# A change to a kernel

A Trainium2 kernel in Tile. Each change is traced through the code before it is run; then its result is given, and at the end why.

## The inputs

From the reference program:

~~~python
D_MODEL = 2048
BATCH = 1
SEQ = 256
DEPTH = 2
N_MIXERS = 2
N_SSD_LAYERS = (DEPTH + 1) // 2
N_FOX_LAYERS = DEPTH // 2
EPS = 1e-6
SSD_EXPAND = 2
SSD_D_INNER = SSD_EXPAND * D_MODEL
SSD_HEAD_DIM = 64
SSD_N_HEADS = SSD_D_INNER // SSD_HEAD_DIM
SSD_N_GROUPS = 8
SSD_HEADS_PER_GROUP = SSD_N_HEADS // SSD_N_GROUPS
SSD_D_STATE = 128
SSD_CONV_K = 4
SSD_CHUNK = 128
SSD_CONV_DIM = SSD_D_INNER + 2 * SSD_N_GROUPS * SSD_D_STATE
SSD_IN_DIM = SSD_D_INNER + SSD_CONV_DIM + SSD_N_HEADS
FOX_N_HEADS = 16
FOX_HEAD_DIM = 128
FOX_WIDTH = FOX_N_HEADS * FOX_HEAD_DIM
FOX_IN_DIM = 3 * FOX_WIDTH + FOX_N_HEADS
FOX_Q_BLOCK = 128
FFN_HIDDEN = int(math.ceil(8 * D_MODEL / 3 / 256) * 256)
PLE_DIM = 256
kernel_name = "hybrid_ssd_fox_sandwich_ple"
~~~

The reference program's inputs, by name, type and shape:

~~~text
x: float32 [1, 256, 2048]
p: float32 [2, 1, 256, 256]
norm_mix_pre: float32 [2, 2048]
norm_mix_post: float32 [2, 2048]
norm_ffn_pre: float32 [2, 2048]
norm_ffn_post: float32 [2, 2048]
ssd_w_in: float32 [1, 2048, 10304]
ssd_conv_w: float32 [1, 4, 6144]
ssd_conv_b: float32 [1, 6144]
ssd_dt_bias: float32 [1, 64]
ssd_a_log: float32 [1, 64]
ssd_d: float32 [1, 64]
ssd_norm_w: float32 [1, 4096]
ssd_w_out: float32 [1, 4096, 2048]
fox_w_in: float32 [1, 2048, 6160]
fox_b_f: float32 [1, 16]
fox_w_out: float32 [1, 2048, 2048]
ffn_w_gate: float32 [2, 2048, 5632]
ffn_w_up: float32 [2, 2048, 5632]
ffn_w_down: float32 [2, 5632, 2048]
ple_w_proj: float32 [2, 256, 2048]
ple_norm: float32 [2, 2048]
ple_w_gate: float32 [2, 2048, 2048]
~~~

## The kernel

This version passes the check below. Parts that the changes do not touch are left out, as marked.

~~~python
from collections import deque
from contextlib import ExitStack, nullcontext
import concourse.bass as bass
import concourse.tile as tile
from concourse import mybir
F32 = mybir.dt.float32
F32R = mybir.dt.float32r
AF = mybir.ActivationFunctionType
ALU = mybir.AluOpType
AX = mybir.AxisListType
PSUM = bass.MemoryType.PSUM
P = 128
T = 256
D = 2048
NCH = D // P
EPS = 1e-6
DIN = 4096
NH = 64
NG = 8
HID = 5632
NHID = HID // P
HALF = NHID // 2
FH = 16
PLE = 256
SW = 1024
LOOK = 2
RAWB = 6
SCRATCH = 8192
WB = 4
FOXS = 128 ** -0.5
FILL_A = 2
FILL_B = 5
PRE_A = 1
TAIL_STAGES = 2
PACED = 2
EARLY = 4
HELD = 6
WARM = 10
TAIL_WIDE = 2
GAP_L = 48
GAP_X = 24
GAP_A = 56
LOW_X = 308
ROOM_X = 576
SHIFT_L = 4
ROOM_L = 64
STEP_V = 512
SHIFT_V = 36
_VEC = {}
_NV = 0
for _n, _w in (
    ("mix_pre0", 16), ("mix_pre1", 16), ("mix_post0", 16), ("mix_post1", 16),
    ("ffn_pre0", 16), ("ffn_pre1", 16), ("ffn_post0", 16), ("ffn_post1", 16),
    ("ssd_norm", 32), ("ssd_d", 32),
    ("conv_b", 48), ("conv_w0", 48), ("conv_w1", 48), ("conv_w2", 48), ("conv_w3", 48),
    ("ple0", 16), ("ple1", 16), ("dt_bias", 1), ("a_log", 1),
):
    _VEC[_n] = _NV
    _NV += _w
def tile_trunk(ctx, tc, a, out):
    nc = tc.nc
    mult, add, sub, mx_, mn_ = ALU.mult, ALU.add, ALU.subtract, ALU.max, ALU.min
    V, A, G, PE = nc.vector, nc.scalar, nc.gpsimd, nc.tensor
    def pool(stack, name, bufs=1, **kw):
        return stack.enter_context(tc.tile_pool(name=name, bufs=bufs, **kw))
    cp = pool(ctx, "cp")
    wp = pool(ctx, "wp")
    whp = pool(ctx, "whp")
    gap_l = pool(ctx, "gap_l")
    wlp = pool(ctx, "wlp")
    hp = pool(ctx, "hp")
    gap_x = pool(ctx, "gap_x")
    xp = pool(ctx, "xp")
    ev = pool(ctx, "ev", bufs=2)
    gap = pool(ctx, "gap")
    psa = pool(ctx, "psa", bufs=6, space=PSUM)
    psm = pool(ctx, "psm", bufs=2, space=PSUM)
    rp = pool(ctx, "rp", space=bass.MemoryType.DRAM)
    cnt = [0]
    def nm(s):
        cnt[0] += 1
        return f"{s}_{cnt[0]}"
    vec = cp.tile([P, _NV], F32, name="vec")
    cst = cp.tile([P, 768], F32, name="cst")
    ident, tri3, nstril, bigm = cst[:, 0:128], cst[:, 128:512], cst[:, 512:640], cst[:, 640:768]
    identr = cp.tile([P, P], F32R, name="identr")
    ones = cp.tile([P, P], F32, name="ones")
    mhalf = cp.tile([P, 2], F32, name="mhalf")
    def halves(pool_, **kw):
        t = pool_.tile([P, ROOM_X], F32R, **kw)
        return bass.AP(t.tensor, t.offset, [list(t.ap[0]), [LOW_X, 2], [1, T]])
    slot = iter(range(1 << 20))
    def newx(c=None):
        c = next(slot) % NCH if c is None else c
        return halves(xp, tag=f"x{c}", name=nm("x"))
    def col(name, c=0, n=P):
        o = _VEC[name] + c
        return vec[:n, o:o + 1]
    plan = []
    def spec(K, W, c0, n, r0=0):
        plan.append((K, [(W, c0 * P, n * P)], r0))
    win, fin = a["ssd_in"], a["fox_in"]
    def spec_split(K, W, sizes, r0=0):
        c = 0
        for n in sizes:
            spec(K, W, c, n, r0)
            c += n
    GU = (6, 4, 4, 4, 4)
# ... lines 109 to 133 left out
    VW = (412, 412, 412, 412, 416)
    VC = [sum(VW[:u]) for u in range(6)]
# ... lines 136 to 142 left out
    stages = []
    for K, cols, r0 in plan:
        n = sum(c[2] for c in cols)
        k = 0
        while k < K:
            kc = min(SW // n, K - k)
            stages.append((cols, r0 + k * P, kc, n))
            k += kc
    emitted = []
    taken = [0]
    low, turn, turn_a = [None], [], [None]
    low_a, took, lag, pe_turn, lastp = [None], [None], [[], []], [None], [None]
    unit_i = [0]
    bg = deque()
    def after(ins):
        return nullcontext() if ins is None else tc.issue_after(ins.ins)
    def emit_stage(a_ins=None, v_ins=None):
        i = len(emitted)
        cols, r, kc, n = stages[i]
        step = n if n % P == 0 else STEP_V
        def view(t, o=0):
            return t[:, o:o + kc * step].rearrange("p (c n) -> p c n", n=step)[:, :, :n]
        raw = wp.tile([P, SW], F32, tag="raw", name=f"raw{i}", bufs=RAWB)
        o = 0
        for W, c0, w in cols:
            nc.sync.dma_start(
                out=view(raw)[:, :, o:o + w],
                in_=W[r:r + kc * P, c0:c0 + w].rearrange("(c p) n -> p c n", p=P))
            o += w
        wh = whp.tile([P, SW], F32R, tag="wh", name=f"wh{i}", bufs=WB)
        wl = wlp.tile([P, SW + ROOM_L], F32R, tag="wl", name=f"wl{i}", bufs=WB)
        raw, wh = view(raw), view(wh)
        wl = view(wl, SHIFT_L + (0 if step == n else SHIFT_V))
        if a_ins is None:
            a_ins, turn_a[0] = turn_a[0], None
        with ExitStack() as order:
            for ins in [a_ins] + lag[0]:
                order.enter_context(after(ins))
            lag[:] = [lag[1], []]
            low_a[0] = A.copy(out=wh, in_=raw)
        with ExitStack() as order:
            for ins in [v_ins] + turn:
                order.enter_context(after(ins))
            turn.clear()
            low[0] = V.tensor_tensor(out=wl, in0=raw, in1=wh.bitcast(F32), op=sub)
        emitted.append((wh, wl, kc))
    def next_stage(look=LOOK):
        i = taken[0]
        taken[0] += 1
        while len(emitted) < len(stages) and len(emitted) <= i + look:
            emit_stage()
        return emitted[i]
    def drain():
        while bg:
            bg.popleft()()
    def unit(rhs, evac, tok=False, pre=None, pops=1, late=(), merge=1, look=LOOK):
        K, cols, _ = plan[unit_i[0]]
        n = sum(c[2] for c in cols)
        unit_i[0] += 1
        nt = 2 if tok else n // P
        if nt == 6:
            merge = TAIL_WIDE
        accs = [psa.tile([P, 512], F32, tag="acc", name=nm("acc")) for _ in range(nt)]
        k0 = 0
        done = 0
        held = []
        while k0 < K:
            wh, wl, kc = next_stage(look if k0 < PACED else LOOK)
            if late and k0 + kc == K:
                late[0]()
            while pre is not None and done < min(k0 + kc + 2, K):
                pre(done)
                done += 1
            held.append((wh, wl, kc, k0))
            k0 += kc
            if K - merge * kc < k0 < K:
                continue
            ordered = nt == 6 and len(held) > 1 and pre is None
            p0, pe_turn[0] = pe_turn[0], None
            with after(p0):
                p = None
                for t in range(nt):
                    with after(p if ordered else None):
                        for wh, wl, kc, kb in held:
                            for c in range(kc):
                                k = kb + c
                                x = rhs(k)
                                st, sp = k == 0, k == K - 1
                                if tok:
                                    xh = x[:, 0, t * P:(t + 1) * P]
                                    o = accs[t][:, :n]
                                    PE.matmul(o, lhsT=xh, rhs=wh[:, c, :], start=st, stop=False)
                                    PE.matmul(o, lhsT=xh, rhs=wl[:, c, :], start=False, stop=False)
                                    last = PE.matmul(o, lhsT=x[:, 1, t * P:(t + 1) * P], rhs=wh[:, c, :],
                                              start=False, stop=sp)
                                else:
                                    o, w = accs[t][:, :T], wh[:, c, t * P:(t + 1) * P]
                                    PE.matmul(o, lhsT=w, rhs=x[:, 0, :], start=st, stop=False)
                                    PE.matmul(o, lhsT=w, rhs=x[:, 1, :], start=False, stop=False)
                                    last = PE.matmul(o, lhsT=wl[:, c, t * P:(t + 1) * P], rhs=x[:, 0, :],
                                              start=False, stop=sp)
                    p = last
            lastp[0] = p
            for _ in range(pops * len(held)):
                if bg:
                    bg.popleft()()
            held = []
        if late:
            late[1]()
        for t in range(nt):
            took[0] = None
            evac(t, accs[t])
            if nt == 6 and t < 2 and took[0] is not None:
                turn_a[0] = took[0][0]
                turn.append(took[0][1])
    mark, dmark, last_v = [None], [None], [None]
    def tmp(tag, shape=(P, T), dt=F32, bufs=2):
        return ev.tile(list(shape), dt, tag=tag, name=nm(tag), bufs=bufs)
    def misc():
        return psm.tile([P, 512], F32, tag="mi", name=nm("mi"))
    def gather(acc, o):
        took[0] = (A.copy(out=o, in_=acc[:, :T]), None)
    def gather_with(acc, o, other, op=mult):
        took[0] = (None, V.tensor_tensor(out=o, in0=acc[:, :T], in1=other, op=op))
    def split(src, dst, w=None):
        if w is None:
            mark[0] = A.copy(out=dst[:, 0, :], in_=src)
            return V.tensor_tensor(out=dst[:, 1, :], in0=src, in1=dst.bitcast(F32)[:, 0, :], op=sub)
        else:
            mark[0] = A.activation(dst[:, 0, :], src, AF.Copy, scale=w)
            return V.scalar_tensor_tensor(out=dst[:, 1, :], in0=src, scalar=w,
                                   in1=dst.bitcast(F32)[:, 0, :], op0=mult, op1=sub)
    def placed(src, dst):
        with tc.issue_after(low_a[0].ins):
            A.copy(out=dst[:, 0, :], in_=src)
        with tc.issue_after(low[0].ins):
            return V.tensor_tensor(out=dst[:, 1, :], in0=src, in1=dst.bitcast(F32)[:, 0, :], op=sub)
    def sumsq(acc, src, first):
        if first:
            return A.activation(acc, src, AF.Square)
        else:
            sq = tmp("sq", bufs=4)
            mark[0] = r = A.activation(sq, src, AF.Square)
            last_v[0] = V.tensor_tensor(out=acc, in0=acc, in1=sq, op=add)
            return r
    def sums_of(acc, src, cs, by=(2,) * 8):
        cs = list(cs)
        return [lambda cc=[cs.pop(0) for _ in range(n)]: [paced_sum(acc, src[i], i == 0)
                                                          for i in cc] for n in by]
    def paced_sum(acc, src, first):
        lag[1].append(paced(sumsq, acc, src, first))
    def joined(first, rest, hold=False):
        with after(lastp[0]):
            ins = first()
        with tc.issue_after(ins.ins):
            for f in rest:
                ins = f()
                if hold:
                    tc.keep_in_program_order(ins)
        if hold:
            pe_turn[0] = ins
    def paced(f, *args):
        with tc.issue_after(low[0].ins):
            r = f(*args)
        turn.append(last_v[0])
        return r
    def rstd_small(acc, n, woven=False, eps=None, eps_of=None):
# ... lines 310 to 318 left out
        if eps is None:
            dmark[0] = V.tensor_scalar(out=ms, in0=ps[:, :2], scalar1=1.0 / n, scalar2=EPS,
                                       op0=mult, op1=add)
        else:
            dmark[0] = V.scalar_tensor_tensor(out=ms, in0=ps[:, :2], scalar=1.0 / n, in1=eps,
                                              op0=mult, op1=add)
        if eps_of is not None:
            dmark[0] = V.tensor_scalar(out=eps_of, in0=ms, scalar1=EPS, scalar2=None, op0=mult)
        rs = tmp("rs", (P, 2), bufs=3)
        G.tensor_tensor(out=rs, in0=ms, in1=mhalf, op=ALU.pow)
        return rs
    def rstd_wide(rs, o):
        rr = [tmp("rh", (P, 2), F32R), tmp("rl", (P, 2), F32R)]
        V.tensor_copy(out=rr[0], in_=rs)
        dmark[0] = V.tensor_tensor(out=rr[1], in0=rs, in1=rr[0].bitcast(F32), op=sub)
        ps = misc()
        for j in range(2):
# ... lines 336 to 339 left out
        if o is not None:
            mark[0] = A.copy(out=o, in_=ps[:, :T])
        return ps[:, :T]
    def sent(rs, woven):
        d = rp.tile([2 * P], F32, tag="rsd", name=nm("rsd"), bufs=2)
        G.dma_start(out=d.rearrange("(p j) -> p j" if woven else "(j p) -> p j", j=2), in_=rs)
        return d
    def fetched(d, o):
        with after(low_a[0]):
            A.dma_start(out=o, in_=d.partition_broadcast(P))
    def log1p_exp_neg_abs(v, new):
        ab = new()
        V.scalar_tensor_tensor(out=ab, in0=v, scalar=-1.0, in1=v, op0=mult, op1=mx_)
        e = new()
        A.activation(e, ab, AF.Exp, scale=-1.0)
        d = ab
        V.tensor_scalar(out=d, in0=e, scalar1=2.0, scalar2=None, op0=add)
        r = new()
        V.reciprocal(out=r, in_=d)
        s = new()
        V.tensor_tensor(out=s, in0=e, in1=r, op=mult)
        q = r
        V.tensor_tensor(out=q, in0=s, in1=s, op=mult)
        pl = ab
        V.tensor_scalar(out=pl, in0=q, scalar1=1.0 / 13, scalar2=None, op0=mult)
        for k in (11, 9, 7, 5, 3):
            V.scalar_tensor_tensor(out=pl, in0=pl, scalar=1.0 / k, in1=q, op0=add, op1=mult)
        o = e
        V.scalar_tensor_tensor(out=o, in0=pl, scalar=1.0, in1=s, op0=add, op1=mult)
        return o
    hx = [hp.tile([P, T + (NCH if c == 0 else 24 if c == NCH - 1 else 0)], F32, name=f"h{c}")
          for c in range(NCH)]
    h = [t[:, :T] for t in hx]
    warm = cp.tile([P, 2], F32, name="warm")
    V.memset(ones, 1.0)
    V.memset(mhalf, -0.5)
    for g_, n_ in ((gap_l, GAP_L), (gap_x, GAP_X), (gap, GAP_A)):
        G.memset(g_.tile([P, n_], F32, name=nm("gap")), 0.0)
    A.activation(warm, mhalf, AF.Exp)
    def load_x(c):
        nc.sync.dma_start(out=h[c], in_=a["xT"][c * P:(c + 1) * P, :])
    A.dma_start(out=hx[0][:, :T + NCH], in_=a["x0"])
    x00 = newx()
    V.tensor_scalar(out=x00[:, 0, :], in0=h[0], scalar1=hx[0][:, T:T + 1], scalar2=None, op0=mult)
    lo0 = V.scalar_tensor_tensor(out=x00[:, 1, :], in0=h[0], scalar=hx[0][:, T:T + 1],
                                 in1=x00.bitcast(F32)[:, 0, :], op0=mult, op1=sub)
    for c in range(3):
        emit_stage(None, None if c else lo0)
        load_x(c + 1)
    wps = misc()
    for _ in range(WARM):
        PE.matmul(wps[:, :P], lhsT=ones, rhs=ones, start=True, stop=True)
    rwide = cp.tile([P, T], F32, name="rwide")
    rwide2 = cp.tile([P, T], F32, name="rwide2")
    ssb = cp.tile([P, T], F32, name="ssb")
    eps_f = cp.tile([P, 2], F32, name="eps_f")
    ssp = cp.tile([P, T], F32, name="ssp")
    rpe = cp.tile([P, T], F32, name="rpe")
    def noop():
        pass
    pts, lo_done, held_pp = [], set(), []
    def load_p(i, mp, pr):
        for c in range(2):
            G.dma_start(out=pr[c], in_=a[f"pT{i}"][c * P:(c + 1) * P, :])
        pts.clear()
        def part(c):
            t = halves(mp, tag=f"psp{c}", name=f"psp{i}_{c}")
            placed(pr[c], t)
            pts.append(t)
        bg.extend((noop, noop, noop, lambda: part(0), lambda: part(1)))
    def filler(pp, us):
        st = [None]
        def tile_(u, t):
            if t == 0:
                unit_i[0] += 1
                st[0] = next_stage(1 if u % 2 == 0 else 0)
            wh, wl, kc = st[0]
            acc = psa.tile([P, 512], F32, tag="acc", name=nm("acc"))
            for c in range(2):
                x = pts[c]
                w = wh[:, c, t * P:(t + 1) * P]
                ins = PE.matmul(acc[:, :T], lhsT=w, rhs=x[:, 0, :], start=c == 0, stop=False)
                if c == 0:
                    tc.keep_in_program_order(ins)
                PE.matmul(acc[:, :T], lhsT=w, rhs=x[:, 1, :], start=False, stop=False)
                PE.matmul(acc[:, :T], lhsT=wl[:, c, t * P:(t + 1) * P], rhs=x[:, 0, :],
                          start=False, stop=c == 1)
            e = lambda: A.copy(out=pp[4 * u + t], in_=acc[:, :T])
            if 4 * (u - us[0]) + t < HELD:
                e()
# ... lines 430 to 432 left out
    def post_norm(fill, eps=None):
        for f in fill[:FILL_A]:
            f()
        rs = rstd_small(ssb, D, eps=eps)
        for _ in range(PRE_A):
            emit_stage(mark[0], dmark[0])
        for f in fill[FILL_A:FILL_B]:
            f()
        ps = rstd_wide(rs, None)
        for f in fill[FILL_B:]:
            f()
        return ps
    def late_ssp(pp, c):
        if c:
            paced_sum(ssp, pp[c], False)
        else:
            sumsq(ssp, pp[c], True)
    def mk_update(new, m, wpost, wpre, xs, r0):
        prev = [None]
        ts = {}
        def chain(f, on=True):
            if prev[0] is None or not on:
                prev[0] = f()
            else:
                with tc.issue_after(prev[0].ins):
                    prev[0] = f()
        def scaled(c):
            ts[c] = new()
            return V.scalar_tensor_tensor(out=ts[c], in0=m[c], scalar=col(wpost, c),
                                          in1=rwide if c else r0, op0=mult, op1=mult)
        def high(c):
            chain(lambda: V.tensor_tensor(out=h[c], in0=h[c], in1=ts[c], op=add))
            x = xs[c][:, 0, :]
            if wpre is None:
                mark[0] = A.copy(out=x, in_=h[c])
            else:
                mark[0] = A.activation(x, h[c], AF.Copy, scale=col(wpre, c))
        def low_(c):
            x, xh = xs[c][:, 1, :], xs[c].bitcast(F32)[:, 0, :]
            if wpre is None:
                return V.tensor_tensor(out=x, in0=h[c], in1=xh, op=sub)
            return V.scalar_tensor_tensor(out=x, in0=h[c], scalar=col(wpre, c), in1=xh,
                                          op0=mult, op1=sub)
        def up(c):
            if c == 0:
                chain(lambda: scaled(0))
                A.copy(out=rwide, in_=r0)
                high(0)
                chain(lambda: scaled(1))
            hi = mark[0]
            if c:
                with tc.issue_after(low[0].ins):
                    chain(lambda: low_(c))
            else:
# ... lines 487 to 500 left out
    def mk_r():
        r = []
        def f1():
            r.append(rstd_small(ssb, D))
        def f2():
            rstd_wide(r[0], rwide)
            V.tensor_scalar(out=rwide2, in0=rwide, scalar1=0.5, scalar2=None, op0=mult)
        return f1, f2
    def mk_r_paced():
        r = []
        def f1():
            with after(low[0]):
                r.append(rstd_small(ssb, D, eps_of=eps_f))
            turn.append(dmark[0])
        def f2():
            with after(low[0]):
                r.append(rstd_wide(r[0], None))
            turn.append(dmark[0])
        def f3():
            with after(low_a[0]):
                lag[1].append(A.copy(out=rwide, in_=r[1]))
            def halved():
                last_v[0] = V.tensor_scalar(out=rwide2, in0=rwide, scalar1=0.5, scalar2=None,
                                            op0=mult)
            paced(halved)
        return f1, f2, noop, f3
    def out_units(sizes, rhs, m_of, pre=None):
        c0 = 0
        for u, n in enumerate(sizes):
            last = u == len(sizes) - 1
            def e(t, acc, c0=c0, last=last):
                c = c0 + t
                m = m_of()
                if last:
                    sumsq(ssb, acc[:, :T], False)
                    V.tensor_copy(out=m[c], in_=acc[:, :T])
                else:
                    gather(acc, m[c])
                    sumsq(ssb, m[c], c == 0)
            unit(rhs, e, pre=pre if u == 0 else None, merge=TAIL_STAGES if last else 1)
            c0 += n
    def tail(i, mpx, m, pp, mk_next):
        xs = [newx() for _ in range(NCH)]
        r0 = post_norm(filler(pp, (0, 1)))
        with ExitStack() as st:
            ap_ = pool(st, f"act{i}", bufs=HALF)
            sgs = []
            def new_sg():
                return ap_.tile([P, T], F32, tag="sg", name=nm("sg"), bufs=6)
            first = [True]
            def silu_a(sg, acc=None):
                if acc is None:
                    last_v[0] = V.tensor_tensor(out=sg, in0=sg, in1=rwide2, op=mult)
                else:
                    gather_with(acc, sg, rwide2)
                th = tmp("th")
                mark[0] = A.activation(th, sg, AF.Tanh)
                return th
            def silu_b(sg, th):
                last_v[0] = V.scalar_tensor_tensor(out=sg, in0=th, scalar=1.0, in1=sg,
                                                   op0=add, op1=mult)
            def ev_g(t, acc):
                sg = new_sg()
                sgs.append(sg)
                if first[0]:
                    gather(acc, sg)
                else:
                    silu_b(sg, silu_a(sg, acc))
            def late_norm():
                bg.extend(sums_of(ssb, h, range(NCH), (4, 4, 4, 4)))
                bg.extend(mk_r_paced())
                ths = {}
                def step(j):
                    if j:
                        paced(silu_b, sgs[j - 1], ths[j - 1])
                    if j < len(sgs):
                        ths[j] = paced(silu_a, sgs[j])
                        lag[1].append(mark[0])
                for j in range(len(sgs) + 1):
                    bg.append(lambda j=j: step(j))
            for half in range(2):
                acts = [halves(ap_, tag="a", name=nm("a")) for _ in range(HALF)]
                c0 = 0
                for n in (GU if half == 0 else GU[::-1]):
# ... lines 585 to 589 left out
                    if begun:
                        late_norm()
                    def ev_u(t, acc, c0=c0, acts=acts, begun=begun):
                        if begun and t == 0:
                            drain()
                            bg.append(noop)
                            for c in range(8):
                                bg.append(lambda c=c: late_ssp(pp, c))
                        up = tmp("g0")
                        gather_with(acc, up, sgs[t])
                        split(up, acts[c0 + t])
# ... lines 601 to 604 left out
                    def e2(t, acc, u=u, half=half):
                        c = u * 4 + t
                        if half == 0:
                            gather(acc, m[c])
                        elif u == 3:
                            V.tensor_tensor(out=m[c], in0=m[c], in1=acc[:, :T], op=add)
                            sumsq(ssb, m[c], False)
                        else:
                            gather_with(acc, m[c], m[c], add)
                            sumsq(ssb, m[c], c == 0)
# ... lines 615 to 619 left out
        pp.extend(pp_.tile([P, T], F32, name=f"ppb{i}_{c}") for c in range(8, NCH))
# ... lines 621 to 624 left out
        def ssp_of(*cs):
            def f():
                for c in cs:
                    paced_sum(ssp, pp[c], False)
            return f
        def pe_small():
            r_pe.append(rstd_small(ssp, D))
            turn.append(dmark[0])
        def pe_wide():
            rstd_wide(r_pe[0], rpe)
        def tanh_(c, src):
            A.activation(ths[c], src, AF.Tanh, scale=0.5)
        def gated(c):
            last_v[0] = V.scalar_tensor_tensor(out=pp[c], in0=ths[c], scalar=1.0, in1=pp[c],
                                               op0=add, op1=mult)
        def normed(c):
            last_v[0] = V.scalar_tensor_tensor(out=pp[c], in0=pp[c], scalar=col(f"ple{i}", c),
                                               in1=rpe, op0=mult, op1=mult)
        def final(c):
            last_v[0] = V.tensor_tensor(out=h[c], in0=h[c], in1=pp[c], op=add)
            if next_xs is None:
                nc.sync.dma_start(out=out[c * P:(c + 1) * P, :], in_=h[c])
            else:
                A.activation(next_xs[c][:, 0, :], h[c], AF.Copy, scale=col("mix_pre1", c))
        def t1(*cs):
            def f():
                for c in cs:
                    ths[c] = gz[c]
                    tanh_(c, gz[c])
            return f
        def t2(*cs):
            return lambda: [paced(gated, c) for c in cs]
        def t3(*cs):
            return lambda: [(paced(normed, c), paced(final, c)) for c in cs]
        def t4(*cs):
            def f():
                for c in cs:
                    x = next_xs[c]
                    def lo(x=x, c=c):
                        last_v[0] = V.scalar_tensor_tensor(
                            out=x[:, 1, :], in0=h[c], scalar=col("mix_pre1", c),
                            in1=x.bitcast(F32)[:, 0, :], op0=mult, op1=sub)
                    paced(lo)
                    lo_done.add(c)
            return f
        def r(*cs):
            return lambda: [paced(normed, c) for c in cs]
        def d(*cs):
            return lambda: [(paced(gated, c), paced(final, c)) for c in cs]
        def seq(*fs):
            return lambda: [f() for f in fs]
# ... lines 676 to 692 left out
        def e3(t, acc, c0):
            c = c0 + t
            gz[c] = pn.tile([P, T], F32, tag="gz", name=nm("gz"), bufs=11)
            gather(acc, gz[c])
        def e3_last(t, acc, c0):
            c = c0 + t
            if t == 0 and next_xs is None:
                drain()
            ths[c] = tmp("th")
            tanh_(c, acc[:, :T])
            if next_xs is None:
                gated(c)
                final(c)
        c0 = 0
        pn = pool(mpx, f"pn{i}", side="right")
        for u, (n, todo) in enumerate(zip(OUT0, (pops0, pops1, pops2, pops3))):
            last = u == len(OUT0) - 1
            up = None
            if u == 0:
                up = mk_update(lambda: pn.tile([P, T], F32, tag="gz", name=nm("pn"), bufs=11), m,
                               f"ffn_post{i}", None, xs2, r0)
            bg.extend(todo)
            unit(lambda k: xs2[k],
                 lambda t, acc, c0=c0, last=last: (e3_last if last else e3)(t, acc, c0),
                 pre=up, look=LOOK if u else 0,
                 merge=TAIL_STAGES if last else 1)
            c0 += n
        bg.extend(after_)
        return next_xs
    xs0 = [x00] + [newx() for _ in range(NCH - 1)]
    wdt = []
    def prep0(c):
        if 2 < c < NCH - 1:
            load_x(c + 1)
        if c == 11:
            nc.sync.dma_start(out=vec, in_=a["vec"])
        if c == 8:
            nc.sync.dma_start(out=cst, in_=a["cst"])
        if c == 12:
            A.copy(out=identr, in_=ident)
        if c == 10:
            nc.sync.dma_start(out=wdt[0], in_=a["w_dt"])
        if c:
            split(h[c], xs0[c], hx[0][:, T + c:T + c + 1])
        sumsq(ssb, h[c], c == 0)
    with ExitStack() as ys:
        yp = pool(ys, "yp", side="right")
        y = [yp.tile([P, T], F32, name=f"y{c}") for c in range(32)]
        with ExitStack() as st:
            sp = pool(st, "sp")
            dp = pool(st, "dp", space=bass.MemoryType.DRAM)
            acd = dp.tile([NH, T], F32, name="acd")
            dtk = rpe.rearrange("p (a n) -> p a n", n=NH)
            bias3 = sp.tile([P, 3, NH], F32, name="bias3")
            cbm = [sp.tile([P, 384], F32, name=f"cbm{g}") for g in range(NG)]
            s2s = ExitStack()
            s2 = pool(s2s, "s2")
            dtT, adT, acT = (s2.tile([NH, T], F32, name=n) for n in ("dtT", "adT", "acT"))
            nega = s2.tile([NH, 1], F32, name="nega")
            bT = [s2.tile([P, T], F32, name=f"bT{g}") for g in range(NG)]
            wdt.append(s2.tile([P, NCH * NH], F32, name="wdt"))
            z00 = y[31]
            def dt_scaled():
                w3 = wdt[0].rearrange("p (c n) -> p c n", n=NH)
                with after(low[0]):
                    turn.append(V.tensor_tensor(
                        out=w3, in0=w3,
                        in1=hx[0][:, T:T + NCH].unsqueeze(2).broadcast_to((P, NCH, NH)),
                        op=mult))
            later_dt = []
            def dt_tasks():
# ... lines 764 to 766 left out
                def dtm():
                    def mm(c):
                        j = c % 2
                        return PE.matmul(ps[j * NH:(j + 1) * NH, :T], lhsT=w3[:, c, :], rhs=h[c],
                                         start=c < 2, stop=c >= NCH - 2)
                    joined(lambda: mm(0), [lambda c=c: mm(c) for c in range(1, NCH)])
                def dt0():
                    vo = wdt[0][:NH, :T]
                    A.copy(out=vo, in_=ps[NH:, :T])
                    V.tensor_tensor(out=v, in0=ps[:NH, :T], in1=vo, op=add)
                    V.tensor_tensor(out=v, in0=v, in1=rwide[:NH], op=mult)
                    V.tensor_scalar(out=v, in0=v, scalar1=col("dt_bias", 0, NH), scalar2=None,
                                    op0=add)
                    l1p = log1p_exp_neg_abs(
                        v, lambda: s2.tile([P, T], F32, tag="ct", name=nm("lg"), bufs=4)[:NH])
                    V.tensor_scalar(out=v, in0=v, scalar1=0.0, scalar2=None, op0=mx_)
                    V.scalar_tensor_tensor(out=dtT, in0=l1p, scalar=2.0, in1=v, op0=mult, op1=add)
                    A.activation(nega, col("a_log", 0, NH), AF.Exp)
                    V.tensor_scalar(out=adT, in0=dtT, scalar1=nega, scalar2=-1.0, op0=mult,
# ... lines 786 to 788 left out
            def dt1():
                ps = misc()
                def turned(i, j):
                    return PE.transpose(out=ps[:, (2 * i + j) * NH:(2 * i + j + 1) * NH],
                                        in_=(dtT, adT)[i][:, j * P:(j + 1) * P],
                                        identity=ident[:NH, :NH])
                joined(lambda: turned(1, 0), [lambda i=i, j=j: turned(i, j)
                                              for i, j in ((1, 1), (0, 0), (0, 1))])
                A.copy(out=dtk.rearrange("p a n -> p (a n)"), in_=ps[:, :4 * NH])
            def dt2():
                ps = misc()
                for j in range(2):
                    PE.matmul(ps[:NH, j * P:(j + 1) * P], lhsT=dtk[:, 2 + j, :],
                              rhs=tri3[:, :P], start=True, stop=True)
                A.copy(out=acT, in_=ps[:NH, :T])
                G.dma_start(out=acd, in_=acT)
            def dt3():
                ps = misc()
                for j in range(2):
                    PE.transpose(out=ps[:, j * 2 * NH:j * 2 * NH + NH],
                                 in_=acT[:, j * P:(j + 1) * P], identity=ident[:NH, :NH])
                PE.matmul(ps[:, NH:2 * NH], lhsT=nstril, rhs=dtk[:, 2, :], start=True, stop=True)
                A.copy(out=bias3.rearrange("p a n -> p (a n)"), in_=ps[:, :3 * NH])
            def conv_silu(acc, cc, o):
                xr = sp.tile([P, T + 3], F32, tag="xr", name=nm("xr"), bufs=2)
# ... lines 814 to 818 left out
                for k in (2, 1, 0):
                    V.scalar_tensor_tensor(out=c, in0=xr[:, k:k + T], scalar=col(f"conv_w{k}", cc),
                                           in1=c, op0=mult, op1=add)
                th = tmp("th")
                A.activation(th, c, AF.Tanh)
                V.scalar_tensor_tensor(out=o, in0=th, scalar=1.0, in1=c, op0=add, op1=mult)
            def ev_0(t, acc):
                if t == 0:
                    gather(acc, z00)
                    bg.extend(later_dt)
                else:
                    conv_silu(acc, 32 + t - 1, bT[t - 1])
            def consts():
                half = vec[:, _VEC["conv_b"]:_VEC["dt_bias"]]
                V.tensor_scalar(out=half, in0=half, scalar1=0.5, scalar2=None, op0=mult)
# ... lines 834 to 837 left out
            def cb2(g, ca, cb_):
                ps = [misc(), misc()]
                def mm(j, b):
                    ct = (ca, cb_)[j]
                    return PE.matmul(ps[j][:, b * T:(T, 384)[b]],
                                     lhsT=bT[g + j][:, b * P:(b + 1) * P], rhs=ct[:, b * P:],
                                     start=True, stop=True)
                joined(lambda: mm(1, 0), [lambda j=j, b=b: mm(j, b)
                                          for j, b in ((1, 1), (0, 0), (0, 1))])
                for j in range(2):
                    V.tensor_tensor(out=cbm[g + j], in0=ps[j][:, :384], in1=tri3, op=mult)
            for u in range(2):
                cts = []
                def ev_c(t, acc, u=u, cts=cts):
                    ct = s2.tile([P, T], F32, tag="ct", name=nm("ct"), bufs=4)
                    conv_silu(acc, 40 + 4 * u + t, ct)
                    cts.append(ct)
# ... lines 855 to 859 left out
            def core_tasks(g, xg):
                S = {}
                for q in range(2):
                    h0 = 8 * g + 4 * q
                    ab = s3[0].tile([P, 4, T], F32, tag="ab", name=nm("ab"), bufs=2)
# ... lines 865 to 868 left out
                def xpose():
                    xd = S["xd"] = s3[0].tile([P, 2, 512], F32, tag="xd", name=nm("xd"), bufs=2)
                    ps = [misc(), misc()]
                    def turned(j, c):
                        return PE.transpose(out=ps[j][:, c * P:(c + 1) * P],
                                            in_=xg[c][:, j * P:(j + 1) * P], identity=ident)
# ... lines 875 to 885 left out
                def decay(q, half):
                    h0 = 8 * g + 4 * q
                    ab = S[f"a{q}"]
                    if half == 0:
                        S[f"E{q}"] = s3[0].tile([P, 4, 384], F32, tag="E", name=nm("E"), bufs=2)
                    E = S[f"E{q}"]
                    with after(low_a[0]):
                        for i in range(2 * half, 2 * half + 2):
                            for b, lo in ((0, 0), (1, P), (2, P)):
                                A.activation(E[:, i, b * P:(b + 1) * P], ab[:, i, lo:lo + P],
                                             AF.Relu, scale=-1.0,
                                             bias=bias3[:, b, h0 + i:h0 + i + 1])
                def decay2(q):
                    E = S[f"E{q}"]
                    with after(low_a[0]):
                        A.activation(E, E, AF.Exp, scale=-1.0)
                    V.tensor_tensor(out=E, in0=E,
                                    in1=cbm[g].unsqueeze(1).broadcast_to((P, 4, 384)),
                                    op=mult)
                def ymm_of(q):
                    E, xd = S[f"E{q}"], S["xd"]
                    ps = S[f"p{q}"] = misc()
                    def mm(pr, s, b):
                        i = 2 * pr + s
                        hl = 4 * q + i
                        o = ps[s * 64:(s + 1) * 64, pr * T:(pr + 1) * T]
                        return PE.matmul(o[:, b * P:], lhsT=xd[:, b, hl * 64:(hl + 1) * 64],
                                         rhs=E[:, i, b * T:(T, 384)[b]], start=b == 0,
                                         stop=b == 1)
                    return [lambda pr=pr, s=s, b=b: mm(pr, s, b)
                            for pr in range(2) for b in range(2) for s in range(2)]
                def ymm():
                    todo = ymm_of(1) + ymm_of(0)
                    joined(todo[0], todo[1:])
                def y_of(q):
                    for pr in range(2):
                        c = 2 * q + pr
                        V.scalar_tensor_tensor(out=y[4 * g + c], in0=xg[c],
                                               scalar=col("ssd_d", 4 * g + c),
                                               in1=S[f"p{q}"][:, pr * T:(pr + 1) * T],
                                               op0=mult, op1=add)
                def ymm_y():
                    ymm()
                    y_of(1)
# ... lines 930 to 933 left out
            def gate_tasks(g, S):
                def gn1():
                    S["rs"] = sent(rstd_small(S["ss"], 512, True), True)
                def gn2():
                    S["rw"] = yp.tile([P, T], F32, tag="grw", name=nm("grw"), bufs=1)
                    fetched(S["rs"], S["rw"])
                def gn3():
                    for c in range(4):
                        yc = y[4 * g + c]
                        last_v[0] = V.scalar_tensor_tensor(out=yc, in0=yc, scalar=col("ssd_norm", 4 * g + c),
                                               in1=S["rw"], op0=mult, op1=mult)
# ... lines 945 to 948 left out
            def next_scale():
                if scale:
                    scale.popleft()()
            xgs, late, later, last7, scale = {}, [], [], [], deque()
            zt = {}
            def z_a(t):
                zt[t] = tmp("th")
                lag[1].append(A.activation(zt[t], later[t][0], AF.Tanh))
            def z_b(t):
                z, yc, ss = later[t]
                V.scalar_tensor_tensor(out=z, in0=zt[t], scalar=1.0, in1=z, op0=add, op1=mult)
                last_v[0] = V.tensor_tensor(out=yc, in0=yc, in1=z, op=mult)
                zt[t] = tmp("sq", bufs=4) if t else ss
                lag[1].append(A.activation(zt[t], yc, AF.Square))
            def z_c(t):
                if t:
                    ss = later[t][2]
                    last_v[0] = V.tensor_tensor(out=ss, in0=ss, in1=zt[t], op=add)
            def z_step(j):
                for f, t in ((z_c, j - 2), (z_b, j - 1), (z_a, j)):
                    if 0 <= t < 4:
                        paced(f, t)
            def xs_unit(g):
                if s3[0] is None:
                    def ev_x(t, acc):
                        if t == 0:
                            drain()
                            s2s.close()
                            s3[0] = pool(st, "s3")
                            xgs[g] = [s3[0].tile([P, T], F32, tag="xg", name=nm("xg"), bufs=8)
                                      for _ in range(4)]
                        conv_silu(acc, 4 * g + t, xgs[g][t])
                else:
                    xgs[g] = [s3[0].tile([P, T], F32, tag="xg", name=nm("xg"), bufs=8)
                                      for _ in range(4)]
                    def ev_x(t, acc):
                        conv_silu(acc, 4 * g + t, xgs[g][t])
# ... lines 986 to 988 left out
            def z_unit(g, pops):
                S = {}
                def ev_z(t, acc):
# ... lines 992 to 1005 left out
                    gated(t, acc, z)
                def gated(t, src, z):
                    yc = y[4 * g + t]
                    gather_with(src, z, rwide2)
                    th = tmp("th")
                    A.activation(th, z, AF.Tanh)
                    V.scalar_tensor_tensor(out=z, in0=th, scalar=1.0, in1=z, op0=add, op1=mult)
                    V.tensor_tensor(out=yc, in0=yc, in1=z, op=mult)
                    sumsq(S["ss"], yc, t == 0)
# ... lines 1015 to 1026 left out
            def ysplit(c):
                if c not in yts:
                    yts[c] = newx() if c < 16 else halves(xq, tag="xq", name=nm("xq"))
                    placed(y[c], yts[c])
# ... lines 1031 to 1038 left out
        for t in range(4):
            acc, yc, ss = later[t]
            z = zp.tile([P, T], F32, name=f"z7_{t}")
# ... lines 1042 to 1044 left out
        low[0] = took[0][1]
# ... lines 1046 to 1048 left out
        def m0():
            if not st0:
                for c in range(32):
                    ysplit(c)
                drain()
                ys.close()
                st0["s"] = ExitStack()
                st0["mp"] = pool(st0["s"], "mp0", side="right")
                st0["m"] = [st0["mp"].tile([P, T], F32, name=f"m0_{c}") for c in range(NCH)]
                st0["pp"] = [st0["mp"].tile([P, T], F32, name=f"pp0_{c}") for c in range(8)]
                load_p(0, st0["mp"], st0["m"][14:])
            return st0["m"]
# ... lines 1061 to 1063 left out
    def mk_next():
        p_ = pool(xr_s, "xb")
        return [halves(p_, tag=f"xb{c}", name=nm("xb")) for c in range(NCH)]
    nxt = tail(0, st0["s"], st0["m"], st0["pp"], mk_next)
    def rhs0(k):
        while k not in lo_done:
            bg.popleft()()
        return nxt[k]
# ... lines 1072 to 1079 left out
    csd = dp.tile([FH, T], F32, name="csd")
    vt = fp.tile([P, 2, D + FH], F32, name="vt")
    fb = fp.tile([P, FH], F32, name="fb")
    G.dma_start(out=fb, in_=a["fox_b"].partition_broadcast(P))
    csT = fp.tile([FH, T], F32, name="csT")
    lft = fp.tile([P, 2, FH], F32, name="lft")
    csq = fp.tile([P, 2, FH], F32, name="csq")
    rq = fp.tile([P, T], F32, name="rq")
    rsm = fp.tile([P, 2], F32, name="rsm")
    def ev_v(u):
        def e(t, acc):
            A.activation(vt[:, t, VC[u]:VC[u + 1]], acc[:, :VW[u]], AF.Copy,
                         scale=rsm[:, t:t + 1])
        return e
    def f1():
        v = fp.tile([P, 2, FH], F32, name="fv")
        V.tensor_tensor(out=v, in0=vt[:, :, D:], in1=fb.unsqueeze(1).broadcast_to((P, 2, FH)),
                        op=add)
        cnt4 = iter(range(4))
        l1p = log1p_exp_neg_abs(
            v, lambda: fp.tile([P, 2, FH], F32, name=f"lg{next(cnt4)}"))
        V.tensor_scalar(out=v, in0=v, scalar1=0.0, scalar2=None, op0=mn_)
        V.scalar_tensor_tensor(out=lft, in0=l1p, scalar=-2.0, in1=v, op0=mult, op1=add)
    def f2():
        ps = misc()
        PE.matmul(ps[:FH, :T], lhsT=lft[:, 0, :], rhs=tri3[:, :T], start=True, stop=False)
        PE.matmul(ps[:FH, P:T], lhsT=lft[:, 1, :], rhs=tri3[:, T:], start=False, stop=True)
        A.copy(out=csT, in_=ps[:FH, :T])
        G.dma_start(out=csd, in_=csT)
    def f3():
        ps = misc()
        for j in range(2):
            PE.transpose(out=ps[:, j * FH:(j + 1) * FH], in_=csT[:, j * P:(j + 1) * P],
                         identity=ident[:FH, :FH])
        A.copy(out=csq.rearrange("p a n -> p (a n)"), in_=ps[:, :2 * FH])
    def load_ck(u):
        ck = fp.tile([P, 4, 384], F32, tag="ck", name=nm("ck"), bufs=2)
        for b, lo in ((0, 0), (1, 0), (2, P)):
            G.dma_start(out=ck[:, :, b * P:(b + 1) * P],
                        in_=csd[4 * u:4 * u + 4, lo:lo + P].partition_broadcast(P))
        for b in (0, 2):
            V.tensor_tensor(out=ck[:, :, b * P:(b + 1) * P], in0=ck[:, :, b * P:(b + 1) * P],
                            in1=bigm.unsqueeze(1).broadcast_to((P, 4, P)), op=add)
        return ck
    rs_v = []
    def v1():
        rs_v.append(rstd_small(ssb, D))
        V.tensor_copy(out=rsm, in_=rs_v[0])
    def v2():
        rs_v.append(sent(rs_v[0], False))
    def scale_q():
        last_v[0] = V.tensor_scalar(out=rq, in0=rwide, scalar1=float(FOXS), scalar2=None, op0=mult)
    def both(t, acc):
        if t == 0:
            for t0 in range(2):
                ev_v(0)(t0, acc0[t0])
        ev_v(1)(t, acc)
# ... lines 1137 to 1144 left out
    RNG = ((0, P), (P, 384))
    def quad_tasks(hds, q, k):
        ck = load_ck(hds[0] // 4)
        S = [{} for _ in hds]
        def scores(j0):
            pss = [misc(), misc()]
            def mm(i, b):
                qT, kT = q[j0 + i], k[j0 + i]
                return PE.matmul(pss[i][:, RNG[b][0]:RNG[b][1]], lhsT=qT[:, b * P:(b + 1) * P],
                                 rhs=kT[:, :(b + 1) * P], start=True, stop=True)
            joined(lambda: mm(1, 0), [lambda i=i, b=b: mm(i, b)
                                      for i, b in ((1, 1), (0, 0), (0, 1))])
            for i in (1, 0):
                hd, ps = hds[j0 + i], pss[i]
                sc = fp.tile([P, 384], F32, tag="sc", name=nm("sc"), bufs=4)
                mxs = fp.tile([P, 2], F32, tag="mxs", name=nm("mxs"), bufs=4)
                sm = fp.tile([P, 2], F32, tag="sm", name=nm("sm"), bufs=4)
# ... lines 1162 to 1171 left out
        def norm(j0):
            for i in (1, 0):
                sc, sm = S[j0 + i]["sc"], S[j0 + i]["sm"]
                V.reciprocal(out=sm, in_=sm)
                for j, (b, e) in enumerate(RNG):
                    V.tensor_scalar(out=sc[:, b:e], in0=sc[:, b:e], scalar1=sm[:, j:j + 1],
                                    scalar2=None, op0=mult)
        def turns(j0):
            pss = [misc(), misc()]
            def turned(i, b):
                return PE.transpose(out=pss[i][:, b * P:(b + 1) * P],
                                    in_=S[j0 + i]["sc"][:, b * P:(b + 1) * P], identity=ident)
            joined(lambda: turned(0, 2), [lambda i=i, b=b: turned(i, b) for i in range(2)
                                          for b in range(3) if (i, b) != (0, 2)],
                   hds[-1] == FH - 1)
            for i in range(2):
                pT = fp.tile([P, 384], F32, tag="pT", name=nm("pT"), bufs=4)
                A.copy(out=pT, in_=pss[i][:, :384])
                S[j0 + i]["pT"] = pT
        def values():
            pss = [misc(), misc()]
            def mm(i, b):
                hd = hds[i]
                o = pss[i // 2][:, (i % 2) * T:(i % 2 + 1) * T]
                return PE.matmul(o[:, b * P:], lhsT=vt[:, b, hd * P:(hd + 1) * P],
                                 rhs=S[i]["pT"][:, b * T:(T, 384)[b]], start=b == 0, stop=b == 1)
# ... lines 1198 to 1208 left out
    for u in range(4):
        qk = [xp.tile([P, ROOM_X], F32, tag=f"x{4 * u + j}", name=nm("qk")) for j in range(4)]
        q = [o[:, :T] for o in qk]
        def ev_q(t, acc, q=q):
            gather_with(acc, q[t], rq)
        unit(lambda k: nxt[k], ev_q)
        kk = [o[:, T:2 * T] for o in qk]
        def ev_k(t, acc, kk=kk):
            gather_with(acc, kk[t], rwide)
# ... lines 1218 to 1220 left out
    def need(c):
        if c >= 12:
            drain()
    def m1():
        if not st1:
            drain()
            st.close()
            xr_s.close()
            st1["s"] = ExitStack()
            st1["mp"] = pool(st1["s"], "mp1", side="right")
            st1["m"] = [st1["mp"].tile([P, T], F32, name=f"m1_{c}") for c in range(NCH)]
            st1["pp"] = [st1["mp"].tile([P, T], F32, name=f"pp1_{c}") for c in range(8)]
            load_p(1, st1["mp"], st1["m"][14:])
        return st1["m"]
# ... lines 1235 to 1238 left out
def _consts(np):
    r = np.arange(P)
    triu = (r[:, None] <= r[None, :]).astype(np.float32)
    cst = np.zeros((P, 768), np.float32)
    cst[:, 0:128] = np.eye(P, dtype=np.float32)
    cst[:, 128:256] = triu
    cst[:, 256:384] = 1.0
    cst[:, 384:512] = triu
    cst[:, 512:640] = -(r[:, None] > r[None, :]).astype(np.float32)
    cst[:, 640:768] = 1e30 * (r[None, :] > r[:, None]).astype(np.float32)
    return cst
def kernel(**inputs):
# ... lines 1251 to 1253 left out
    I = {k: np.asarray(v) for k, v in inputs.items()}
    f = np.float32
    vec = np.zeros((P, _NV), f)
    def put(name, v):
        v = v.reshape(-1, P).T
        vec[:, _VEC[name]:_VEC[name] + v.shape[1]] = v
# ... lines 1260 to 1290 left out
    aps = {k: nc.dram_tensor(k, v.shape, mybir.dt.from_np(v.dtype), kind="ExternalInput").ap()
           for k, v in arrays.items()}
    o = nc.dram_tensor("outT", (D, T), F32, kind="ExternalOutput").ap()
# ... lines 1294 to 1298 left out
~~~

## The check

Each version is built for the chip and then run in the instruction-level simulator with its race detector on. The run must end, and the outputs must be finite and agree with the reference within bounds. A version can fail by a data race, a semaphore race, a deadlock, NaN or inf, wrong values, a read of memory that it has not written, or a refusal by the build. The simulator fills memory that was never written with NaN and refuses most reads of bytes that still belong to an earlier tile. Tile gives a tile its slot at its first write; tiles of one tag take their slots in the order in which the code first writes them, while other ready work may be reordered; a deadlock over slots is found when the kernel is built. The race detector takes semaphore waits and drains, with what follows from them, as order. Queue order serves between TensorE's matmuls and transposes, except in the row-tile case below; on another engine it does not order a compute instruction's write after an earlier compute instruction's read, whatever the distance. It also counts as data races, when nothing orders them, two engines on one PSUM bank and 32-partition quadrant, reads included; two matmuls from different row tiles of one tiling mode into one bank and quadrant; and two Pool instructions in which different Q7 cores both read or both write the same 16 partitions, the cores being counted from each operand's start partition. A wait on an engine's compute instruction covers its earlier compute instructions. Most reads of SBUF or PSUM bytes last written under another tensor's name are refused, padding included.

## Change 1, to the kernel above

~~~diff
--- before.py
+++ after.py
@@ -73,7 +73,8 @@
     xp = pool(ctx, "xp")
     ev = pool(ctx, "ev", bufs=2)
     gap = pool(ctx, "gap")
-    psa = pool(ctx, "psa", bufs=6, space=PSUM)
+    psa = pool(ctx, "psa", bufs=4, space=PSUM)
+    pst = pool(ctx, "pst", bufs=2, space=PSUM)
     psm = pool(ctx, "psm", bufs=2, space=PSUM)
     rp = pool(ctx, "rp", space=bass.MemoryType.DRAM)
     cnt = [0]
@@ -195,6 +196,11 @@
     def drain():
         while bg:
             bg.popleft()()
+    bank = [None]
+    def half_bank(t):
+        if t % 2 == 0:
+            bank[0] = psa.tile([P, 512], F32, tag="acc", name=nm("acc"))
+        return bank[0][:, t % 2 * T:(t % 2 + 1) * T]
     def unit(rhs, evac, tok=False, pre=None, pops=1, late=(), merge=1, look=LOOK):
         K, cols, _ = plan[unit_i[0]]
         n = sum(c[2] for c in cols)
@@ -202,7 +208,8 @@
         nt = 2 if tok else n // P
         if nt == 6:
             merge = TAIL_WIDE
-        accs = [psa.tile([P, 512], F32, tag="acc", name=nm("acc")) for _ in range(nt)]
+        accs = [pst.tile([P, 512], F32, tag="wide", name=nm("acc")) if tok else half_bank(t)
+                for t in range(nt)]
         k0 = 0
         done = 0
         held = []
@@ -414,7 +421,7 @@
                 unit_i[0] += 1
                 st[0] = next_stage(1 if u % 2 == 0 else 0)
             wh, wl, kc = st[0]
-            acc = psa.tile([P, 512], F32, tag="acc", name=nm("acc"))
+            acc = half_bank(t)
             for c in range(2):
                 x = pts[c]
                 w = wh[:, c, t * P:(t + 1) * P]
~~~

### Trace

1. The diff, hunk by hunk.
 - Pools: `psa` goes from 6 to 4 slots, a new PSUM pool `pst` gets 2 slots, `psm` keeps 2.
 - `half_bank(t)`: even t makes a new tile [P,512] with tag "acc"; odd t returns columns 256..511 of the same tile.
 - `unit`: token units take `pst` tiles with tag "wide"; the others take half banks.
 - `filler`: `acc = half_bank(t)`, a half bank for each output tile.

2. PSUM space. A [P,512] F32 tile is 2048 bytes, one bank. 4 + 2 + 2 = 8 banks of 8, the same total as 6 + 2. This fits.

3. Shapes. `half_bank` returns an AP of [P,256]. Users slice it: `accs[t][:, :T]` in `unit`, `acc[:, :T]` in `gather`, `gather_with`, `sumsq(ssb, acc[:, :T], ...)`, `tanh_(c, acc[:, :T])`, and `acc[:, :T]` in `filler`. T = 256, so all stay within the half. Token units use `accs[t][:, :n]` with n up to 416 and `acc[:, :VW[u]]`; these keep full 512-wide tiles. The offset 256 columns is 1024 bytes, aligned to 4.

4. Accumulation flags in a shared bank. In `unit`, non-tok, the loop order is: per group of held stages, for t in range(nt), for c, the three matmuls with `st = k == 0`. The first stage has kc = min(SW // n, K). For n = 512, SW // n = 2, so kc = 2, and K is 16 or more for most units. So at the first stage t = 0 issues k = 0 with `start=True` into columns 0..255 of the bank, then k = 1 with start False. Then t = 1 issues k = 0 with `start=True` into columns 256..511 of the same bank, on the same 128 partitions. At the next stage t = 0 issues k = 2 with start False into columns 0..255.

5. What does the second start do to the first group's partial? The Trainium skill's page on PSUM states that a first matmul clears the written bits over the whole 2 KiB bank on the quadrants it writes, whichever bytes it writes; the data stays, but the next matmul without the flag overwrites where the bit is clear. So after t = 1's start, the bits of columns 0..255 are clear. At stage 2, t = 0, k = 2: `PE.matmul(o, lhsT=w, rhs=x[:, 0, :], start=st, stop=False)` has st False, finds the bits clear, and overwrites. The sum of k = 0 and k = 1 is lost from the even tile.

6. Could the order on the engine save it? A saving order would run all of t = 0's K steps before t = 1's start. The code writes t inside the stage loop, and `PE` reads each stage once. For K = 16 with kc = 2 there are 8 stages, and `merge=1` processes stage by stage: `if K - merge * kc < k0 < K: continue` with merge 1 gives 14 < k0 < 16, never true for even k0. So t = 0 at stage 1, t = 1 at stage 1, t = 0 at stage 2 is the written order. Could the scheduler place t = 1's start before t = 0's first matmul? Both are TensorE writes to one tile; Tile tracks dependencies within a tensor at bank level, and the two TensorE instructions get queue order only. Either of the two orders between the halves at stage 1 matters: if t = 1's start came first, t = 0's start would clear t = 1's bits instead. Whichever start is second erases the other's bits, unless the other group has ended or has not begun. Since the later stages' weights need slots (`WB = 4`) released by earlier stages' reads, which include both t = 0 and t = 1 of that stage, a whole-K run of t = 0 before t = 1's start is impossible for 8 stages: t = 0 would need stages 5 to 8 while t = 1 still holds stage 1.

7. Which units meet it? The first unit has pre `prep0`; its evacuation `ev_0` has t = 0 as z00 and t = 1.. as B groups. Its nt comes from n in the plan, whose lines are left out in part, but t - 1 indexes several bT, so nt exceeds 1. GU contains 6 and 4, n = 768 and 512, with `SW // 768 = 1`, kc = 1; here also t = 1's k = 0 start clears t = 0's. In the q/k units nt = 4 is shown by `for j in range(4)`, with `evac` at q[t]. So every normal unit loses part of its even tiles.

8. For the 6-tile units with kc = 1, merge = 2 and K = 16: `K - 2 < k0 < 16` holds only at k0 = 15, so only the last two stages merge. The start problem remains in the first trip: t = 0 keeps k = 1..15 plus nothing of k = 0. A dropped share of 1/16 of the contraction (or 2/16 with kc = 2) is about a quarter or a third of the standard deviation of the output, far outside any fp32-split tolerance.

9. `filler`: inside `tile_`, for each t both c steps run (c = 0 start, c = 1 stop), so K = 2 finishes in one pass. t = 1's start comes after t = 0's last matmul in the code, and `tc.keep_in_program_order(ins)` sits on the c = 0 matmul. The bits cleared then belong to a finished group, whose data stays. An evacuation may read one half while the other has still to be written; same-bank access by two engines is serialized within a tensor by Tile. This place closes for values. Lines 430 to 432 are partly left out and are not relied on.

10. Races on the bank in `unit`: evacuations by ScalarE and VectorE of halves of one tile, such as `gather` with `A.copy` and `gather_with` with V. Tile's bank tracker serializes different engines in one tensor's bank, so no collision follows from the printed lines.

11. Deadlock over slots. A 6-tile unit now needs 3 of 4 banks, a 4-tile unit 2; `bank[0]` is replaced at each even t. `both` holds `acc0` over two token units: `for t0 in range(2): ev_v(0)(t0, acc0[t0])` runs while evacuating the second unit. That means the accumulators of unit 0 (2 tiles, tag "wide") are alive while unit 1 writes its own 2 tiles of the same tag, with only 2 slots.

12. Is that a cycle? Unit 1's first matmul into its first "wide" tile needs unit 0's first tile released, whose last read is `ev_v(0)` traced in unit 1's `evac`, after unit 1's matmuls in program text. The read itself depends only on unit 0's matmuls and on `rsm`, written by `v1`: `V.tensor_copy(out=rsm, in_=rs_v[0])`. Releases follow dependency, so the reader could be scheduled ahead of the later tile's first write if nothing in its chain sits behind unit 1's matmuls on an engine's fixed order. ScalarE's `ev_v` carries no printed `after`. `v1` comes through `rstd_small(ssb, D)`, whose PE matmul into `misc()` needs no wide slot, and `ssb` from updates whose issue lines are partly left out (1137 to 1144 hide how `v1` is queued). In background tasks, `paced` ties steps by `tc.issue_after(low[0].ins)` to weight splits; those splits need `wl` slots (`WB = 4`) freed by matmuls of unit 1. If sums that feed `v1` are popped so far inside unit 1 that their splits need slots freed by unit 1's matmuls, the chain closes: the read of unit 0's tiles waits for `rsm`, that for splits of later stages, those for weight slots, those for unit 1's matmuls, those for unit 0's tiles.

13. Testing the chain further. The reason `acc0` is held at all is that `rsm` is not ready when unit 0 ends; the old 6 slots gave room for 2 + 2 and more. Next-layer inputs also pass through `rhs0`, which pops `bg` until `lo_done` has k, so the h finals are traced during unit 0, and `ssb` sums of h follow these. `sums_of` pops call `paced_sum`, which ties each sum after `low[0]`, the last emitted split. With LOOK = 2 stages ahead and 4 weight slots, a sum popped s stages into unit 1 follows a split whose slot is freed by unit 1's matmul of stage about s - 2. If any sum lies beyond about 2 stages into unit 1, the cycle is certain and is found at build. With one pop per stage and 16 chunks plus `v1` to place, unit 0 (kc = 2, since SW // 412 = 2, 8 stages) has 8 pops by default, filled partly by `after_` tasks; the rest fall in unit 1. The `unit` calls are hidden, so pops and the position of `v1` are not printed.

14. Correction to the certainty of step 13: the printed lines show the holding of `acc0` and the pacing, and `both` as the reason; the exact pop positions are left out. The chain is strongly suggested, since evaluation at unit 0's end was not possible in the passing code, but is not proved line by line.

15. Weighing. Two faults stand: lost partial sums, by the PSUM page, in the even tiles of ordinary units whose bank takes a second start; and a likely slot cycle on tag "wide" around `both`, which the build would report before any run. The deadlock would be met first if real, but rests on hidden lines; the clearing of bits by the second start follows from printed lines on every schedule. Forecast: the version fails with wrong values, with a deadlock at build as the next candidate.

Verdict before the run: it gives wrong values (chance of passing: 2 in 100).

### Result

The version deadlocked.

~~~text
DeadlockException: Deadlock detected!
Tile acc_955_19456 (needed by I-19464, InstMatmult from kernel.py::241) is waiting for a slot of tag 'wide' of pool 'pst' (bufs=2); all of that tag's slots are held by acc_951_19265, acc_952_19266.
Tile wh572_19508 (needed by I-19510, InstTensorCopy from kernel.py::183) is waiting for a slot of tag 'wh' of pool 'whp' (bufs=4); all of that tag's slots are held by wh568_19398, wh569_19417, wh570_19460, wh571_19484.
Tile raw578_19657 (needed by I-19658, InstDMACopy from kernel.py::169) is waiting for a slot of tag 'raw' of pool 'wp' (bufs=6); all of that tag's slots are held by raw572_19506, raw573_19530, raw574_19554, raw575_19578, raw576_19602, raw577_19623.
Tile sq_965_19572 (needed by I-19573, InstActivation from kernel.py::292) is waiting for a slot of tag 'sq' of pool 'ev' (bufs=4); all of that tag's slots are held by sq_961_19524, sq_962_19527, sq_963_19548, sq_964_19551.
If the tiles on a line above must be live at the same time, raise bufs= for their tag or give some of them another tag.
  line 1301, in kernel: with tile.TileContext(nc, schedule_with_timeline_sim=True) as tc, ExitStack() as ctx:
~~~

## Trying a fix

Steps 11 to 13 found this slot cycle: `acc_955_19456` waits for tag 'wide', bufs=2, held by `acc_951_19265` and `acc_952_19266`; the wh, raw and sq lines queue behind it. The token tiles need the former six slots. Step 5's second start, still hidden, is mended too.

~~~diff
--- before.py
+++ after.py
@@ -74,6 +74,5 @@
     ev = pool(ctx, "ev", bufs=2)
     gap = pool(ctx, "gap")
-    psa = pool(ctx, "psa", bufs=4, space=PSUM)
-    pst = pool(ctx, "pst", bufs=2, space=PSUM)
+    psa = pool(ctx, "psa", bufs=6, space=PSUM)
     psm = pool(ctx, "psm", bufs=2, space=PSUM)
     rp = pool(ctx, "rp", space=bass.MemoryType.DRAM)
@@ -209,5 +208,5 @@
         if nt == 6:
             merge = TAIL_WIDE
-        accs = [pst.tile([P, 512], F32, tag="wide", name=nm("acc")) if tok else half_bank(t)
+        accs = [psa.tile([P, 512], F32, tag="acc", name=nm("acc")) if tok else half_bank(t)
                 for t in range(nt)]
         k0 = 0
@@ -245,5 +244,9 @@
                                 else:
                                     o, w = accs[t][:, :T], wh[:, c, t * P:(t + 1) * P]
-                                    PE.matmul(o, lhsT=w, rhs=x[:, 0, :], start=st, stop=False)
+                                    with after(opened if st and t % 2 else None):
+                                        begun = PE.matmul(o, lhsT=w, rhs=x[:, 0, :],
+                                                          start=st and t % 2 == 0, stop=False)
+                                    if st:
+                                        opened = begun
                                     PE.matmul(o, lhsT=w, rhs=x[:, 1, :], start=False, stop=False)
                                     last = PE.matmul(o, lhsT=wl[:, c, t * P:(t + 1) * P], rhs=x[:, 0, :],
~~~

Two held token tiles and the next two fit in six slots, and 6 + 2 banks make 8. Ordinary units still pack two outputs per bank. The even half's start clears the whole bank; the odd half, issued after it, finds clear bits and overwrites, then adds. The main risk is that the simulator counts the odd half's first matmul, which has no start, as a read of an earlier tile's bytes. Chance of passing: 72 in 100.

The patched version stopped with an error in the simulator.

~~~text
RuntimeError: I-671: start=False matmul into acc_23_249 outside an open accumulation group in that PSUM bank (none started, already stopped, or the data belongs to another group): missing start=True?
~~~

### A second try, on top of the first

The run shows the slot cycle gone: it built, and a second fault appeared. The first patch fell short there. It left the odd half without any start, relying on bits cleared by the even half's start. I-671, a matmul with start=False into `acc_23_249`, is refused as outside an open group: the even half's last matmul still carries the stop (`stop=sp`) and comes before the odd half's last matmuls, so the group is already stopped there. Two starts are no cure, since the second clears the first's bits. The repair must supply one group per bank: one start that writes all 512 columns with zeros, then only adding matmuls for both halves, and one stop on the bank's last matmul. `filler` finishes each half before the next start, so it keeps its own flags. The zeros come from the `gap` tile, already filled.

~~~diff
--- before.py
+++ after.py
@@ -197,7 +197,10 @@
             bg.popleft()()
     bank = [None]
-    def half_bank(t):
+    def half_bank(t, shared=False):
         if t % 2 == 0:
             bank[0] = psa.tile([P, 512], F32, tag="acc", name=nm("acc"))
+            if shared:
+                PE.matmul(bank[0][:, :], lhsT=ones, rhs=zero[:, :1].broadcast_to((P, 512)),
+                          start=True, stop=False)
         return bank[0][:, t % 2 * T:(t % 2 + 1) * T]
     def unit(rhs, evac, tok=False, pre=None, pops=1, late=(), merge=1, look=LOOK):
@@ -208,5 +211,5 @@
         if nt == 6:
             merge = TAIL_WIDE
-        accs = [psa.tile([P, 512], F32, tag="acc", name=nm("acc")) if tok else half_bank(t)
+        accs = [psa.tile([P, 512], F32, tag="acc", name=nm("acc")) if tok else half_bank(t, True)
                 for t in range(nt)]
         k0 = 0
@@ -229,5 +232,5 @@
                 p = None
                 for t in range(nt):
-                    with after(p if ordered else None):
+                    with after(p if ordered or (t % 2 and not tok) else None):
                         for wh, wl, kc, kb in held:
                             for c in range(kc):
@@ -244,12 +247,8 @@
                                 else:
                                     o, w = accs[t][:, :T], wh[:, c, t * P:(t + 1) * P]
-                                    with after(opened if st and t % 2 else None):
-                                        begun = PE.matmul(o, lhsT=w, rhs=x[:, 0, :],
-                                                          start=st and t % 2 == 0, stop=False)
-                                    if st:
-                                        opened = begun
+                                    PE.matmul(o, lhsT=w, rhs=x[:, 0, :], start=False, stop=False)
                                     PE.matmul(o, lhsT=w, rhs=x[:, 1, :], start=False, stop=False)
                                     last = PE.matmul(o, lhsT=wl[:, c, t * P:(t + 1) * P], rhs=x[:, 0, :],
-                                              start=False, stop=sp)
+                                              start=False, stop=sp and (t % 2 == 1 or t == nt - 1))
                     p = last
             lastp[0] = p
@@ -385,5 +384,6 @@
     V.memset(mhalf, -0.5)
     for g_, n_ in ((gap_l, GAP_L), (gap_x, GAP_X), (gap, GAP_A)):
-        G.memset(g_.tile([P, n_], F32, name=nm("gap")), 0.0)
+        zero = g_.tile([P, n_], F32, name=nm("gap"))
+        G.memset(zero, 0.0)
     A.activation(warm, mhalf, AF.Exp)
     def load_x(c):
~~~

Each shared bank has one group over all 512 columns, zeroed first and stopped last, so neither half loses bits or lies outside a group. An odd half follows its even half, as in the text. No SBUF or PSUM is added. Risks: the step-0 moving operand may be refused, a hidden caller may depend on the flags, or the zeroing matmuls at the head of a unit may disturb a slot order. These weigh moderately. Chance of passing: 66 in 100.

The patched version passed the check.

The last run confirms that six slots end the slot cycle and that the zeroed group passes. The patched version was not run on a chip. It cures both faults; `pst` is given up, and each bank taken in an ordinary `unit` costs a zeroing matmul. "Each shared bank has one group" holds only there: `filler` still gives each half its own start, the second after the first group has ended. No run tested the added `t % 2` order alone. "need the former six slots" is false: `both` needs four. "The repair must supply one group" is too strong: the Trainium skill's PSUM page allows the first patch's flags.

## Why change 1 failed

The rule, from the message: tiles of one tag that must be live together need that many slots. `both` reads the first token unit's accumulators only in the second's evacuation, and those reads wait for `rsm`, so four live together; before the change the six slots of `psa` held them. The `wh` and `sq` lines of the message show splits and sums of squares stuck in the same deadlock; that these sums feed `rsm` rests on left-out lines.

The second rule is the Trainium skill's, on its PSUM page: a start clears the written bits of the whole bank on the quadrants it writes, so two open groups there cannot both start. Before the change each accumulator had its own bank. The simulator asks more, as its message puts it: here a matmul without a start must fall in an open group.

On a chip. The build stops while the instructions are being ordered, so no program exists and nothing reaches a chip.

The trace in hindsight. Step 15 went wrong. Steps 11 to 13 had the right cycle, but step 15 ranked it below lost partial sums because it "rests on hidden lines". A slot cycle stops the build, so no value could be compared before it. The printed code already gave the weight: `both` holds two accumulators across the next unit, which needs two more, against `bufs=2`; `ev_v` needs `rsm`; and the delayed evacuation suggests that `rsm` is unfinished when the first unit ends, with `paced_sum` tied to the splits.

Step 13 also counted 16 chunks as if one pop each; `sums_of` by default packs two per task, `by=(2,) * 8`.

The second fault, steps 4 to 8, stands by the PSUM page, but no run reached a second start while the first group was open: the build stopped first, and the first try had already removed that start from `unit`. The patched version still shares the bank and lacks the fault, since one zeroing start opens it for both halves.

To carry over. When accumulators are moved to a pool of their own, count for each tag the tiles whose reads cannot finish before the next unit writes, including evacuations deferred to it, add the tiles which that unit writes itself, and rank a slot cycle at build before any wrong value at run time. When two accumulation groups on the same quadrants of one bank are open at once, only the first matmul there may carry a start; to pass this simulator, put the one stop on the bank's last matmul. Groups that end before the next begins may each have their own start.
